# A change to a kernel

A Trainium2 kernel in Tile. Each change is traced through the code before it is run; then its result is given, and at the end why.

## The inputs

From the reference program:

~~~python
D_MODEL = 1024
BATCH = 1
SEQ = 256
DEPTH = 1
CTX_LEN = 256
GRID_W = 64
POOL_WINDOWS = (2, 4, 8, 16)
POOL_GROUPS = len(POOL_WINDOWS)
POOL_GROUP_DIM = 128
POOL_WIDTH = POOL_GROUPS * POOL_GROUP_DIM
GLA_HEADS = 4
GLA_DK = D_MODEL // 2
GLA_DV = D_MODEL
GLA_HK = GLA_DK // GLA_HEADS
GLA_HV = GLA_DV // GLA_HEADS
GLA_GATE_RANK = 16
GLA_GATE_NORMALIZER = 16.0
GLA_CHUNK = 64
N_BRANCHES = 2
IN_WIDTHS = (POOL_WIDTH, GLA_DK, GLA_DK, GLA_DV, GLA_DV, N_BRANCHES * D_MODEL, 2 * GLA_GATE_RANK)
IN_SPLITS = tuple(int(s) for s in np.cumsum(IN_WIDTHS)[:-1])
D_IN = int(sum(IN_WIDTHS))
N_GROUPS = 4
EXPERTS_PER_GROUP = 8
N_EXPERTS = N_GROUPS * EXPERTS_PER_GROUP
TOP_K_IN_GROUP = 2
D_EXPERT = D_MODEL // 2
MOD_CHUNKS = 6
EPS = 1e-6
DEPTH_2 = 2
CHUNK = 64
RMS_EPS = 1e-6
DN_WIDTH = D_MODEL // 2
DN_DHEAD = 128
DN_HEADS = DN_WIDTH // DN_DHEAD
DN_CONV = 4
SA_WIDTH = D_MODEL // 4
SA_DHEAD = 64
SA_HEADS = SA_WIDTH // SA_DHEAD
SA_DKV = SA_DHEAD
IDX_HEADS = 4
def setup_inputs(seed=0):
    out = dict(first_inputs(seed))
    for name, value in second_inputs(seed + 1).items():
        if name != "x":
            out[name + "_2"] = value
    return out
def setup_inputs(seed=0):
    import zlib
    import numpy as np
    out = dict(_drawn_inputs(seed))
    spreads = {}
    factors = {'router_grp_b': 8.0,
     'router_exp_b': 4.342,
     'hg_lb_2': 8.0,
     'hg_norm_2': 10.397,
     'gla_onorm_g': 2.914,
     'dn_norm_2': 5.892,
     'g_ffn_post_2': 3.044}
    for name, (base, spread) in spreads.items():
        noise = np.random.default_rng([zlib.crc32(name.encode()), seed]).standard_normal(out[name].shape)
        drawn = base * np.exp(spread * noise) if base else spread * noise
        out[name] = jnp.asarray(drawn.astype(out[name].dtype))
    for name, factor in factors.items():
        out[name] = (out[name] * factor).astype(out[name].dtype)
    return out
~~~

## The kernel

This version passes the check below. Parts that the changes do not touch are left out, as marked.

~~~python
import contextlib
import itertools
import numpy as _np
import concourse.bass as bass
import concourse.tile as tile
from concourse import mybir
F32 = mybir.dt.float32
F32R = mybir.dt.float32r
BF16 = mybir.dt.bfloat16
I32 = mybir.dt.int32
AF = mybir.ActivationFunctionType
OP = mybir.AluOpType
AX = mybir.AxisListType
P = 128
S = 256
D = 1024
KJ = D // P
# ... lines 18 to 22 left out
def _consts():
# ... lines 24 to 27 left out
    c["ident"] = (a == b)
    c["tri"] = same & (a <= b)
    c["ones"] = _np.ones((P, P))
# ... lines 31 to 33 left out
    for w, name in zip((2, 4, 8, 16), ("band0", "band1", "band2", "band3")):
        t = _np.arange(64)
        lo, hi = _np.clip(t - w // 2, 0, 64), _np.clip(t + w // 2, 0, 64)
        s = _np.arange(64)[:, None]
        m = ((s >= lo[None]) & (s < hi[None])) / (hi - lo)[None].astype(_np.float32) - _np.eye(64)
# ... lines 39 to 53 left out
class K:
# ... lines 55 to 60 left out
    def c(self, name):
        k = _CI[name]
        t, k = ((self.cst, k) if k < N_CONST1 else (self.cstb, k - N_CONST1) if k < N_CONST2
                else (self.cst2, k - N_CONST2))
        return t[:, k * P:(k + 1) * P]
    def wtile(self):
        return self.wst.tile([P, 2048], F32, name="w", tag="w")
    def slot(self, tag):
# ... lines 69 to 72 left out
        return self.wtile() if tag == "w" else self.t8("w8", tag) if tag in self.n8 else self.mw(tag)
    def load(self, dst, src):
        return self.nc.sync.dma_start(dst, src)
# ... lines 76 to 79 left out
    def bk(self, user="dense"):
        return self.bank(next(self.rings[user]))
# ... lines 82 to 92 left out
    def rsq(self, v, scale=1.0, tag=""):
        V, pool = self.nc.vector, self.sml
        n = v.shape[-1]
        k2 = -_np.sign(scale) * (abs(scale) / 2) ** (1 / 3)
# ... lines 97 to 99 left out
        V.tensor_scalar(t.bitcast(I32), v.bitcast(I32), 1, None, op0=OP.logical_shift_right)
# ... lines 101 to 117 left out
    def sums(self, x, tag):
# ... lines 119 to 122 left out
        self.nc.vector.tensor_scalar(v, ss[:, 0:1], ss[:, 1:2], D * EPS, op0=OP.add, op1=OP.add)
        return v
    normed0, first = None, []
    def diag(self, r, first=None):
        dg = self.sml.tile([P, P], F32, name="dg", tag="dg", bufs=2)
        ins = self.nc.vector.tensor_scalar(dg, self.c("ident"), r, None, op0=OP.mult).ins
# ... lines 129 to 132 left out
    def split(self, hi, lo, src):
        self.nc.scalar.copy(hi, src)
        with self.tc.issue_after(self.normed0) if self.normed0 else contextlib.nullcontext():
            self.nc.vector.tensor_sub(lo, src, hi.bitcast(F32))
    def hl(self, shape):
        hi = self.spl.tile([P, 1024], F32R, name="whi", tag="whi")
        lo = self.spl.tile([P, 1024], F32R, name="wlo", tag="wlo")
        n = shape[0] * shape[1]
        return [t[:, :n].rearrange("p (j c) -> p j c", j=shape[0]) for t in (hi, lo)]
    def mm(self, out, l, r, start=True, stop=True):
        return self.nc.tensor.matmul(out, l, r, start=start, stop=stop, skip_group_check=True)
# ... lines 144 to 147 left out
    def dense(self, view, pieces, X, evac, tokens=False, blocks=((0, P), (P, P)), apart=False, slot="w"):
# ... lines 149 to 152 left out
        for c0, n in pieces:
            self.load(w[:, :, o:o + n], view[:, :, c0:c0 + n])
            o += n
        if not isinstance(X, list):
            X = [X]
        accs = [self.bk() for _ in X]
        def mms(a, xh, xl, hi, lo, j0):
            for n in range(2):
                for j in range(4):
                    k = j0 + j
                    first, last = k == 0 and n == 0, k == kj - 1
                    if tokens:
                        ts = slice(n * P, (n + 1) * P)
                        self.mm3(a[:, n * S:n * S + width], xh[:, k, ts], xl[:, k, ts], hi[:, j, :], lo[:, j, :],
                                 first, last)
                    else:
                        s0, m = blocks[n]
                        self.mm3(a[:m, n * S:(n + 1) * S], hi[:, j, s0:s0 + m], lo[:, j, s0:s0 + m],
                                 xh[:, k, :], xl[:, k, :], first, last)
        parts = []
        for j0 in range(0, kj, 4):
            hi, lo = self.hl((4, width))
            self.split(hi, lo, w[:, j0:j0 + 4, :])
            if apart:
                parts.append((hi, lo, j0))
            else:
                for a, (xh, xl) in zip(accs, X):
                    mms(a, xh, xl, hi, lo, j0)
# ... lines 181 to 185 left out
    def build(self):
        tc, nc = self.tc, self.nc
        with (tc.tile_pool(name="const", bufs=1) as self.cp,
# ... lines 189 to 191 left out
              tc.tile_pool(name="ps", bufs=1, space=bass.MemoryType.PSUM) as self.psA):
            self.cst = self.cp.tile([P, N_CONST1 * P], F32, name="cst")
            self.x = self.cp.tile([P, 2, D], F32, name="x")
# ... lines 195 to 198 left out
            else:
                self.load(self.cst, self.i["consts"][:, :N_CONST1 * P])
                self.load(self.x, self.i["x"][0].rearrange("(t p) d -> p t d", t=2))
                self.ring(pre=(0, 1, 2, 3))
                with tc.tile_pool(name="v2t", bufs=1) as tp:
# ... lines 204 to 208 left out
            else:
# ... lines 210 to 213 left out
                self.load(self.out[0].rearrange("(t p) d -> p t d", t=2), self.x)
    n8 = dict(C=2, X=2, V=2, K=1, S=1)
    order1 = ("g3 h0 ga v3 start pb v2 h1 u1 v0 g0 v1 u0 m lr1 q1 k0 g2 g1 lr0 k1 h2 h3 la end q0").split()
    x_at, apart1 = 1, True
    emit1 = ("m m lr0 m lr1 q1 m v0 v1 k0 m q0 la g0 m m g1 h0 k1 v2 h1 m v3 m m m m u0 g3 m ga0 ga1 m g2 ga2 ga3 "
             "u1 h2 pb2 m h3 pb1 pb3 ga4 ga5 ga6 pb0 m ga7").split()
# ... lines 220 to 223 left out
    def block1(self):
        tc = self.tc
        with (tc.tile_pool(name="p8", bufs=1) as self.p8,
              tc.tile_pool(name="b1c", bufs=1) as self.b1p):
            self.ring(dense=(0, 1, 2), h0=(3, 4), h1=(5, 6), la=(3, 4, 5, 6), mod=(7,), out=(3, 4, 5, 6), pre=(0, 1, 2))
            with tc.tile_pool(name="g1", bufs=1) as self.gp:
# ... lines 230 to 234 left out
                    self.moe()
    def mod_tile(self, ci, j, ps, w, sm_):
        wv = self.i["w_mod"][0].rearrange("(p j) c -> p j c", j=KJ)
        self.load(w, wv[:, j, ci * 2048:(ci + 1) * 2048])
        for g in range(4):
            self.mm(ps[32 * g:32 * g + 32, :], sm_[:, j, :], w[:, g * 512:(g + 1) * 512], j == 0, j == KJ - 1)
    def mod_cols(self, msb):
        ps = self.bk("pre")
        out = ps[:, :32].rearrange("p (j n w) -> p j n w", n=2, w=2)
        cols = self.c("ident").rearrange("k (n h r) -> k h n r", n=2, h=2)
        for j in range(KJ):
# ... lines 246 to 265 stand in the diff
        T = lambda name, shape, dt=F32, tag=None, bufs=1: gp.tile([P, *shape], dt, name=name, tag=tag or name, bufs=bufs)
        h3 = lambda t: t.rearrange("p (j t) -> p j t", t=S)
        L = lambda k: self.level(k, self.order1)
        with L("start"):
            cT, n1g, mb = T("cT", (2, KJ)), T("n1g", (KJ,)), T("mb", (2, KJ))
            ld = nc.scalar.dma_start
            ld(cT[:, 0, :], i["c"][0].rearrange("(p j) -> p j", j=KJ))
            ld(cT[:, 1, :], i["c_ctx"].rearrange("(p j) -> p j", j=KJ))
# ... lines 274 to 280 stand in the diff
            V.memset(wl, 0.0)
            sm_, sg_ = T("sm_", (KJ, 32)), T("sg_", (2, KJ))
            V.memset(sm_, 0.0)
            wv = i["w_in"][0].rearrange("(p j) c -> p j c", j=KJ)
            self.table = nc.scalar.preload_act_table_set("natural_log_exp_and_others").ins
            with self.tc.issue_after(self.table):
                nc.scalar.activation(sg_, cT, AF.Exp, scale=-1.0)
            ld = nc.gpsimd.dma_start
            ld(n1g, i["norm1_g"][0].rearrange("(p j) -> p j", j=KJ))
            ld(mb, i["b_mod"][0, :2 * D].rearrange("(w p j) -> p w j", p=P, j=KJ))
            for d in range(2):
                ld(wl[:, :, 32 * d:32 * d + 16], wv[:, :, 5632 + 16 * d:5648 + 16 * d])
            ld(rows[0:4, :], i["gla_ab_f"][0].rearrange("(r c) -> r c", c=P))
            ld(rows[4:8, :], i["gla_ab_b"][0].rearrange("(r c) -> r c", c=P))
            ld(rows[8:12, :], i["pool_scale"][0].rearrange("(r c) -> r c", c=P))
            a2 = gp.tile([48, 512], F32, name="a2")
# ... lines 297 to 300 left out
            V.tensor_tensor(sm_[:, :, 0:2].rearrange("p j w -> p w j"), cT, sg_, op=OP.mult)
            psm = self.bk("mod")
            for j in range(KJ):
                self.mod_tile(0, j, psm, self.slot("XXCCKwwX"[j]), sm_)
                if j == self.x_at:
                    self.load(self.x, i["x"][0].rearrange("(t p) d -> p t d", t=2))
            self.m1 = T("m1", (512,))
            nc.gpsimd.memset(self.m1, 1.0)
            for z in (0, 256, 320, 384, 448):
                nc.gpsimd.memset(self.m1[:, z:z + 1], 0.0)
            nT = []
            for x in (ctx, self.x):
                o = h3(self.t8("nT", "V"))
                for t in range(2):
                    dg = self.diag(self.rsq(self.sums(x[:, t, :], ""), D ** 0.5))
                    for j0 in (0, 4):
                        ps = self.bk("pre")
                        for j in range(4):
                            self.mm(ps[:, j * P:(j + 1) * P],
# ... lines 320 to 326 stand in the diff
            onc = T("onc", (KJ,))
            for q in range(4):
                gq(onc[32 * q:32 * q + 32, :], i["gla_onorm_g"][0].rearrange("(p j) -> p j", j=KJ))
            self.cstb = bp.tile([P, (N_CONST2 - N_CONST1) * P], F32, name="cstb")
            gq(self.cstb, i["consts"][:, N_CONST1 * P:N_CONST2 * P])
            mc = self.mod_cols(msb)
            A, B = T("A", (2, KJ)), T("B", (2, KJ))
            with self.tc.issue_after(late):
                V.tensor_scalar(mb[:, 1, :], mb[:, 1, :], 1.0, None, op0=OP.add)
            wj = lambda n: mc[:, :, n, :].rearrange("p j w -> p w j")
            bc = lambda a: a[:, None, :].to_broadcast([P, 2, KJ])
            V.tensor_tensor(A, wj(1), bc(mb[:, 1, :]), op=OP.add)
            V.tensor_tensor(A, A, bc(n1g), op=OP.mult)
            V.tensor_tensor(B, wj(0), bc(mb[:, 0, :]), op=OP.add)
            CX = []
            for w, n, tag in ((1, nT[0], "C"), (0, nT[1], "X")):
                hi, lo = (h3(self.t8(m, tag, F32R)) for m in ("ah", "al"))
                for j in range(0, KJ, 2):
                    for q, eng in ((j, nc.scalar), (j + 1, V)):
                        a, b = A[:, w, q:q + 1], B[:, w, q:q + 1]
                        if eng is V:
                            V.tensor_scalar(n[:, q, :], n[:, q, :], a, b, op0=OP.mult, op1=OP.add)
                        else:
# ... lines 350 to 359 stand in the diff
        C, X = CX
        kall = self.t8("kall", "K").rearrange("p (h w t) -> p h w t", h=4, w=2)
        qT = T("qT", (4, S))
        vc, vx = (self.t8(n, "V").rearrange("p (t c) -> p t c", t=2) for n in ("vc", "vx"))
        sg = self.t8("sg", "S").rearrange("p (t c) -> p t c", t=2)
        lrT = gp.tile([48, 512], F32, name="lrT")
        G = dict(lrT=lrT, a2=a2, col=col, kall=kall, qT=qT, vc=vc, vx=vx, sg=sg, T=T, la={})
        wlh, wll = (l3(n, F32R) for n in ("wlh", "wll"))
        psl = self.bk()
        def lr(w):
            if w == 0:
                with self.tc.issue_after(late):
                    self.split(wlh, wll, wl)
            ah, al = CX[w]
            ts = slice(w * S, (w + 1) * S)
# ... lines 375 to 377 left out
        def k(n):
            def ev(*a):
                for w in range(2):
                    nc.scalar.copy(kall[:, 2 * n:2 * n + 2, w, :], a[w])
# ... lines 382 to 384 left out
        def v(n):
            def ev(*a):
                V.tensor_copy(vc[:, :, n * S:(n + 1) * S], a[0])
                nc.scalar.copy(vx[:, :, n * S:(n + 1) * S], a[1])
            self.dense(wv, [(1536 + 256 * n, 256)], [C, X], ev, tokens=True)
        def th(out, a, x):
            t = T("th", (2, S), bufs=2)
            with self.tc.issue_after(self.last_ln):
                nc.scalar.activation(t, a, AF.Tanh, scale=0.5)
# ... lines 394 to 408 left out
        def u(n):
            uN, pT = T("uN", (2, S)), T("pT", (2, S))
# ... lines 411 to 415 left out
            nc.scalar.copy(pT, h3(ps))
            ps = self.bk()
            for b in range(2):
                self.mm(ps[:, b * S:(b + 1) * S], pw[:, 2 * n + b, :], pT[:, b, :])
# ... lines 420 to 429 left out
        g1b = bp.tile([P, D], F32, name="g1b")
        self.g2b = bp.tile([P, D], F32, name="g2b")
        AB2 = bp.tile([P, 2, KJ], F32, name="AB2")
        self.A2, self.B2 = AB2[:, 0, :], AB2[:, 1, :]
        n2g = T("n2g", (KJ,))
        gq(n2g, i["norm2_g"][0].rearrange("(p j) -> p j", j=KJ))
        for d, c0 in ((g1b, 2 * D), (self.g2b, 5 * D)):
            gq(d, i["b_mod"][0:1, c0:c0 + D].to_broadcast([P, D]))
        for n, c0 in ((1, 3 * D), (0, 4 * D)):
            gq(AB2[:, n, :], i["b_mod"][0, c0:c0 + D].rearrange("(p j) -> p j", j=KJ))
        self.rw, self.rb = bp.tile([P, KJ, 36], F32, name="rw"), bp.tile([P, 36], F32, name="rb")
        gq(self.rw[:, :, :4], i["router_grp_w"][0].rearrange("(p j) c -> p j c", j=KJ))
        gq(self.rw[:, :, 4:], i["router_exp_w"][0].rearrange("(p j) c -> p j c", j=KJ))
        gq(self.rb[:, :4], i["router_grp_b"].to_broadcast([P, 4]))
# ... lines 444 to 467 stand in the diff
            name, n = e.rstrip("0123456789"), e[len(e.rstrip("0123456789")):]
            with L(e if e in self.order1 else name):
                steps[name](*([int(n)] if n else []))
                if e == "k0":
                    for a in later:
                        self.load(*a)
        with L("end"):
            self.router()
        with L("end"):
            oh, ol = (h3(self.t8(n, "V", F32R)) for n in ("oh", "ol"))
            for j0 in range(0, KJ, 2):
                ps = self.bk("out")
                for j in range(2):
                    for t in range(2):
                        nc.tensor.transpose(ps[:, j * S + t * P:j * S + (t + 1) * P],
                                            sg[:, t, :].rearrange("p (f j) -> p j f", j=KJ)[:, j0 + j, :], self.c("ident"))
# ... lines 484 to 488 left out
        self.gates, self.g1b = gates, g1b
        return oh, ol
    def mixer1_out(self, oh, ol):
        nc, i = self.nc, self.i
        V = nc.vector
        h3 = lambda t: t.rearrange("p (j t) -> p j t", t=S)
        gates = self.gates
        with self.level("end", self.order1):
            mh, ml = (h3(self.t8(n, "X", F32R)) for n in ("mh", "ml"))
            gv_ = i["w_gla_br"][0].rearrange("(p j) c -> p j c", j=KJ)
            for n in range(4):
                s = slice(2 * n, 2 * n + 2)
# ... lines 501 to 511 left out
            def mm(t, k, hi, lo):
                ts = slice(t * P, (t + 1) * P)
                for n in range(2):
                    cs = slice(n * 512, (n + 1) * 512)
                    self.last_mm = self.mm3(ys[t][n], mh[:, k, ts], ml[:, k, ts], hi[:, 0, cs], lo[:, 0, cs], k == 0, k == KJ - 1).ins
            late = []
            for q in range(0, KJ, 2):
                w = self.slot(self.slots_o[q // 2]).rearrange("p (j c) -> p j c", j=2)
                self.last_load = self.load(w, wv[:, q:q + 2, :]).ins
                if q in self.fetch_o and "moe" in self.stages:
                    self.wfetch(1)
                for j in range(2):
                    k = q + j
                    hi, lo = (a[:, j:j + 1, :] for a in (self.xh, self.xl)) if q == 2 else self.hl((1, D))
                    self.split(hi, lo, w[:, j:j + 1, :])
                    mm(0, k, hi, lo)
                    if q in (0, 4):
                        mm(1, k, hi, lo)
                    else:
                        late.append((1, k, hi, lo))
            for t in range(2):
# ... lines 533 to 535 left out
                for n in range(2):
                    cs = slice(n * 512, (n + 1) * 512)
                    V.tensor_tensor(ys[t][n], ys[t][n], self.g1b[:, cs], op=OP.mult)
                    self.x_done = V.tensor_tensor(self.x[:, t, cs], self.x[:, t, cs], ys[t][n], op=OP.add).ins
    def gla_decay(self, h, d, G):
        nc, T = self.nc, G["T"]
        V = nc.vector
        ps = self.bk("la")
# ... lines 544 to 546 left out
        nc.scalar.activation(tmp, ps, AF.Abs, bias=b)
        V.tensor_scalar(la, ps, b, 0.0, op0=OP.add, op1=OP.min)
        with self.tc.issue_after(self.table):
            nc.scalar.activation(tmp, tmp, AF.Exp, scale=-1.0)
        self.last_ln = nc.scalar.activation(tmp, tmp, AF.Ln, bias=1.0).ins
        V.tensor_tensor(la, la, tmp, op=OP.subtract)
        G["la"][h, d] = la
    def gla_head(self, h, G):
        nc, T = self.nc, G["T"]
        V = nc.vector
        bk = lambda: self.bk(f"h{h % 2}")
        c3 = lambda t: t.rearrange("p (n t) -> p n t", t=64)
        kh, qh, vc, vx, sg = G["kall"][:, h], G["qT"][:, h, :], G["vc"], G["vx"], G["sg"]
        hs = slice(h * S, (h + 1) * S)
        qd, ki, st = [], [], [{}, {}]
        for d in range(2):
# ... lines 563 to 568 left out
            nc.scalar.activation(dec[:, :, None], last, AF.Exp, scale=1.0 / 16)
            lb = last.to_broadcast([P, 4, 64])
# ... lines 571 to 579 left out
            nc.scalar.activation(rem, rem, AF.Exp, scale=1.0 / 16)
            V.tensor_tensor(rem, rem, kh.rearrange("p w t -> p (w t)"), op=OP.mult)
            nc.scalar.activation(qe, cum, AF.Exp, scale=1.0 / 16)
            V.tensor_tensor(qe, qe, qh, op=OP.mult)
            nc.scalar.activation(ke, cum, AF.Exp, scale=-1.0 / 16)
# ... lines 585 to 588 left out
            for t in range(4):
                nc.tensor.transpose(ps[:, t * P:(t + 1) * P], rem[:, t * P:(t + 1) * P], self.c("ident"))
            kr = T("krN", (512,), bufs=3)
            nc.scalar.copy(kr, ps)
# ... lines 593 to 596 left out
            nc.scalar.copy(s, ps[:, :S])
            order = (0, 1, 2, 3) if d == 0 else (3, 2, 1, 0)
            for n in order:
# ... lines 600 to 603 left out
                r = slice(64 * (n % 2), 64 * (n % 2) + 64)
# ... lines 605 to 609 left out
        for d in range(2):
            ps = bk()
            for t in range(2):
                ts = slice(t * P, (t + 1) * P)
# ... lines 614 to 617 left out
            V.copy_predicated(w(s), self.c(("tri", "trit")[d]).bitcast(I32)[:, None, :].to_broadcast([P, 2, P]),
                              w(ps[:, :S]))
            sc.append(s)
        V.tensor_tensor(sc[0], sc[0], sc[1], op=OP.add)
        ps = bk()
        for t in range(2):
            o = ps[:, t * S:(t + 1) * S]
            self.mm(o, sc[0][:, t * P:(t + 1) * P], vx[:, t, hs], True, False)
            for n in (2 * t, 2 * t + 1):
                r = slice(64 * (n % 2), 64 * (n % 2) + 64)
# ... lines 628 to 642 left out
    def moe_setup(self):
        nc, i, mx = self.nc, self.i, self.mx
        V = nc.vector
# ... lines 646 to 665 left out
        self.xh, self.xl = (mx.tile([P, 2, D], F32R, name=n) for n in ("xnh", "xnl"))
    def router(self):
        V = self.nc.vector
        ps = self.bk("pre")
        for j in range(KJ):
            self.mm(ps[:, :36], self.B2[:, j:j + 1].to_broadcast([P, P]), self.rw[:, j, :], j == 0, j == KJ - 1)
        V.tensor_tensor(self.rb, ps[:, :36], self.rb, op=OP.add)
        V.tensor_tensor(self.rw, self.rw, self.A2[:, :, None].to_broadcast([P, KJ, 36]), op=OP.mult)
    def wfetch(self, n=1, after=None):
        for _ in range(n):
            if self.wnext < len(self.wparts):
# ... lines 677 to 679 left out
                if src is None:
                    self.rows = w.rearrange("p (k c) -> p k c", k=2)
                    for k, r in enumerate((self.i["final_norm_g"][None, :], self.i["g_mix_pre_2"][0:1, :])):
                        self.load(self.rows[:, k, :], r.to_broadcast([P, D]))
                    self.nc.vector.tensor_tensor(self.rows[:, 1, :], self.rows[:, 0, :], self.rows[:, 1, :], op=OP.mult)
                    continue
                w = w.rearrange("p (q j c) -> p q j c", q=len(src), j=src[0].shape[1])
                with self.tc.issue_after(after) if after else contextlib.nullcontext():
                    for q, v in enumerate(src):
                        self.load(w[:, q], v)
                self.wready.append([w[:, 0, j] for j in range(w.shape[2])] if len(src) == 1 else w)
    def load_first(self):
        for w, (e, j) in self.firsts:
            self.load(w, self.wfirst[e][0][:, 2 * j:2 * j + 2, :])
    def moe(self):
        tc, nc, mx = self.tc, self.nc, self.mx
        self.phase()
        self.ring(pre=(0, 1, 2, 7), acc=(3, 4, 5, 6))
# ... lines 698 to 711 left out
    def route(self, xh, xl, cw, pos, ovw, cnt):
        tc, nc, mx = self.tc, self.nc, self.mx
        V = nc.vector
# ... lines 715 to 721 left out
        self.accs = [[self.bk("acc") for n in range(2)] for t in range(2)]
        rs, pl = [], []
        for t in range(2):
            x = self.x[:, t, :]
            xT = xTs[:, :, t * P:(t + 1) * P]
            rs.append(self.rsq(self.sums(x, "r"), D ** 0.5, "r"))
            for j0 in (0, 4):
                ps = self.bk("pre")
                with tc.issue_after(self.last_mm):
                    for j in range(4):
                        nc.tensor.transpose(ps[:, j * P:(j + 1) * P], x.rearrange("p (f j) -> p j f", j=KJ)[:, j0 + j, :],
                                            self.c("ident"))
                nc.scalar.copy(xT[:, j0:j0 + 4, :], ps.rearrange("p (j t) -> p j t", j=4))
            ps = self.bk("pre")
# ... lines 736 to 738 left out
            with tc.issue_after(self.last_mm):
                for n in range(2):
                    self.mm(self.accs[t][n], self.c("ident"), x[:, n * 512:(n + 1) * 512], True, False)
        for t in range(2):
            r, ps = rs[t], pl[t]
            with tc.issue_after(self.x_done) if not t else contextlib.nullcontext():
# ... lines 745 to 755 left out
                V.tensor_tensor(em.rearrange("p (g e) -> p g e", g=4), lg[:, 8:].rearrange("p (g e) -> p g e", g=4),
                                mk[:, :, None].to_broadcast([P, 4, 8]), op=OP.add)
# ... lines 758 to 761 left out
                ps = self.bk("pre")
                if t:
                    self.mm(ps[:, :N_EXP], self.c("ones"), sel[:, 0, :], True, False)
# ... lines 765 to 768 left out
        for t in range(2):
# ... lines 770 to 772 left out
            for j0 in (0, 4):
                js = slice(j0, j0 + 4)
# ... lines 775 to 780 left out
        V.tensor_reduce(oc, over, axis=AX.XY, op=OP.add)
        ps = self.bk("pre")
        self.mm(ps[:1, :1], oc, self.c("ones")[:, :1])
# ... lines 784 to 795 left out
        V.tensor_tensor(ovw, over, cw, op=OP.mult)
# ... lines 797 to 799 left out
    def one_hot(self, g, t, pos):
        o = self.mx.tile([P, S], F32R, name="oh", tag="oh", bufs=2)
        self.last_oh = self.nc.vector.tensor_tensor(
            o.rearrange("p (e s) -> p e s", e=4), self.iota1[:, None, :].to_broadcast([P, 4, CAP]),
            pos[:, t, 4 * g:4 * g + 4, None].to_broadcast([P, 4, CAP]), op=OP.is_equal).ins
# ... lines 805 to 809 left out
    def overflow(self, xh, xl, ovw, hT, oh):
        tc, nc, i = self.tc, self.nc, self.i
        V = nc.vector
        f4 = [w.rearrange("p j c -> p (j c)") for w, _ in self.firsts]
        tl = lambda name, w: self.mx.tile([P, w], F32, name=name)
        for j in range(KJ):
            ps = self.bk("pre")
            for t in range(2):
                for x in (xh, xl):
                    self.mm(ps[:, t * P:(t + 1) * P], x[:, t, j * P:(j + 1) * P].bitcast(F32),
                            self.c("ident"), x is xh, x is xl)
            V.tensor_scalar(hT[:, j, :], ps[:, :S], self.A2[:, j:j + 1], self.B2[:, j:j + 1], op0=OP.mult, op1=OP.add)
        cnt, col, m = tl("e", 1), tl("ocol", 2), tl("om", N_EXP)
        V.memset(cnt, 0.0)
        with tc.For_i(0, N_EXP, 1) as e:
# ... lines 825 to 828 left out
            for f in range(4):
                ps = self.bk("pre")
                for k, n in enumerate(("moe_w1", "moe_w3")):
                    v = i[n][0].rearrange("e (p j) c -> e p j c", j=KJ)
                    w = f4[1 + k].rearrange("p (j c) -> p j c", j=KJ)
                    self.load(w, v[bass.ds(e, 1), :, :, f * P:(f + 1) * P].rearrange("e p j c -> (e p) j c"))
# ... lines 835 to 839 left out
            for n in range(2):
                cs = slice(n * 512, (n + 1) * 512)
                pss = [self.bk("pre") for _ in range(2)]
                for f in range(0, 4, 2):
                    w = f4[1 + f // 2].rearrange("p (f c) -> p f c", f=2)
                    self.load(w, v[bass.ds(e, 1), :, f:f + 2, cs].rearrange("e p f c -> (e p) f c"))
# ... lines 846 to 848 left out
                for t in range(2):
                    o = f4[3][:, t * 512:(t + 1) * 512]
                    V.scalar_tensor_tensor(o, pss[t], col[:, t:t + 1], self.g2b[:, cs], op0=OP.mult, op1=OP.mult)
                    self.mm(self.accs[t][n], self.c("ident"), o, False, False)
# ... lines 853 to 858 left out
        pair, before = None, None
# ... lines 860 to 887 left out
    def weighted(self, k, t, oh, cw):
        o = self.mx.tile([P, P], F32, name="ohw", tag="ohw", bufs=2)
        two = lambda a: a.rearrange("p (e s) -> p e s", e=2)
        self.nc.vector.tensor_tensor(two(o), two(oh[:, (k % 2) * P:(k % 2 + 1) * P].bitcast(F32)),
                                     cw[:, t, 2 * k:2 * k + 2, None].to_broadcast([P, 2, CAP]), op=OP.mult)
        return o
    def gather(self, xh, xl, oh, xg=None):
        nc, V = self.nc, self.nc.vector
        A, B = self.A2, self.B2
        if xg is None:
            xg = self.mx.tile([P, KJ, S], F32, name="xg", tag="xg")
        pss = [self.bk("pre") for _ in range(KJ // 2)]
        for t in range(2):
            for j in range(KJ):
# ... lines 902 to 904 left out
                if t and j % 2:
                    ps = pss[j // 2]
                    V.tensor_scalar(xg[:, j - 1, :], ps[:, :S], A[:, j - 1:j], B[:, j - 1:j], op0=OP.mult, op1=OP.add)
                    nc.scalar.activation(xg[:, j, :], ps[:, S:], AF.Identity, scale=A[:, j:j + 1], bias=B[:, j:j + 1])
        return xg
    def up(self, pr, xg, ohw):
        nc, V, mx = self.nc, self.nc.vector, self.mx
        h = []
        for _ in range(2):
            ps = self.bk("pre")
# ... lines 915 to 927 left out
        V.tensor_tensor(hid, hid, h[1], op=OP.mult)
# ... lines 929 to 931 left out
    def turn(self, sh, PT, pw, ohw):
        nc, V = self.nc, self.nc.vector
        ps = self.bk("pre")
        for j in range(4):
            nc.tensor.transpose(ps[:, j * P:(j + 1) * P], sh[:, :512].rearrange("s (p j) -> s j p", j=4)[:, j, :],
                                self.c("ident"))
        nc.scalar.copy(sh[:, 512:].rearrange("p (j s) -> p j s", j=4), ps.rearrange("p (j s) -> p j s", j=4))
        ps = self.bk("pre")
        for t in range(2):
            nc.tensor.transpose(ps[:, t * P:(t + 1) * P], ohw[t], self.c("ident"))
# ... lines 942 to 945 left out
    def down2(self, sh, PT, pw, ohw):
        hT = sh[:, 512:].rearrange("p (j s) -> p j s", j=4)
        ys = [self.bk("pre") for _ in range(2)]
# ... lines 949 to 955 left out
    def add(self, c, width, ps, sh, PT, pw, ohw, last=False):
        cs = slice(c * width, (c + 1) * width)
        n, o = divmod(c * width, 512)
        yg = sh[:, o if last else n * 512:][:, :width]
        self.nc.vector.scalar_tensor_tensor(yg, ps[:, :width], pw, self.g2b[:, cs], op0=OP.mult, op1=OP.mult)
        if c == 0:
            self.yhl = [self.spl.tile([P, 1024], F32R, name="wlo", tag="wlo") for _ in range(2)]
        yh, yl = (a[:, cs] for a in self.yhl)
        self.split(yh, yl, yg)
# ... lines 965 to 968 left out
    def down_last(self, *pair):
# ... lines 970 to 972 left out
        for c in range(5):
            if c < 4:
                pss.append(self.bk("pre"))
# ... lines 976 to 983 left out
    def gains(self, n):
        cs = slice(n * 512, (n + 1) * 512)
# ... lines 986 to 988 left out
        for t in range(2):
            self.nc.vector.tensor_tensor(self.x[:, t, cs], self.accs[t][n], self.rows[:, 1, cs], op=OP.mult)
        for t in range(2):
            self.square(self.accs[t][n], self.s1[t][:, n:n + 1])
    def finish(self):
        nc = self.nc
        self.tail = []
        for t in range(2):
            for j0 in (0, 4):
                ps = self.bank((0, 1, 2, 7)[2 * t + j0 // 4])
                for j in range(4):
                    nc.tensor.transpose(ps[:, j * P:(j + 1) * P],
                                        self.x[:, t, :].rearrange("p (f j) -> p j f", j=KJ)[:, j0 + j, :], self.c("ident"))
                self.tail.append((t, j0, ps))
        for t in range(2):
            for n in range(2):
                cs = slice(n * 512, (n + 1) * 512)
                nc.vector.tensor_tensor(self.x[:, t, cs], self.accs[t][n], self.rows[:, 0, cs], op=OP.mult)
                self.square(self.x[:, t, cs], self.s2[t][:, n:n + 1])
    def tail_factors(self, t):
        V = self.nc.vector
        a, b = self.s1[t], self.s2[t]
        V.tensor_scalar(a[:, 0:1], a[:, 0:1], a[:, 1:2], D * EPS, op0=OP.add, op1=OP.add)
        V.tensor_scalar(b[:, 0:1], b[:, 0:1], b[:, 1:2], None, op0=OP.add)
        V.scalar_tensor_tensor(b[:, 0:1], a[:, 0:1], EPS, b[:, 0:1], op0=OP.mult, op1=OP.add)
        return self.rsq(b[:, 0:1], D ** 0.5, "s")
    def scale_x(self):
        for t in range(2):
            r = self.rsq(self.s1[t][:, 0:1], D ** 0.5, "r")
            for n in range(2):
                cs = slice(n * 512, (n + 1) * 512)
                with self.tc.issue_after(self.normed0) if self.normed0 else contextlib.nullcontext():
                    self.nc.vector.tensor_scalar(self.x[:, t, cs], self.x[:, t, cs], r, None, op0=OP.mult)
    order = ("gates v1 z1 v0 chunks cq q1 hg q0 bq cf inv out z0 sp1 rest sp0 k0 ci qi k1 cg").split()
    emit = ("k0 k1 qi bq sp0 ci inv v1 v0 q1 q0 rest cq z0 z1 chunks cg sp1 hg").split()
    banks = dict(dense=(0, 1), delta=(2, 3, 4), hgrn=(5, 6), sparse=(7,), out=(0, 1, 6, 7), pre=(2, 3))
    plain, lates = 1, (5, 6)
    order2, emit2 = order, emit
    def vec2_load(self, tp):
        i, gq = self.i, self.nc.gpsimd.dma_start
        self.rows2 = []
        for l in range(2):
            rows = tp.tile([54, P], F32, name=f"rows2{l}")
            gq(rows[0:48, :], i["dn_conv_2"][l].rearrange("k (n c) -> (k n) c", c=P))
            gq(rows[48:49, :], i["dn_norm_2"][l:l + 1, :])
            for q in range(2):
                gq(rows[49:50, 64 * q:64 * q + 64], i["hg_norm_2"][l:l + 1, :])
            gq(rows[50:54, :], i["hg_lb_2"].rearrange("l (n c) -> (l n) c", c=P))
# ... lines 1037 to 1041 left out
            gq(al0[:, :4], i["dn_a_log_2"][l:l + 1, :].to_broadcast([P, 4]))
            gq(al0[:, 4:], i["dn_dt_bias_2"][l:l + 1, :].to_broadcast([P, 4]))
            self.rows2.append((rows, fr, al0))
    def vec2(self):
        nc, i, vp = self.nc, self.i, self.v2p
        self.v2 = []
        for l in range(2):
            v = {}
            rows, fr, al0 = self.rows2[l]
            ps = self.bk("pre")
            nc.tensor.transpose(ps[:, :54], rows, self.c("ident")[:54, :54])
            for q in range(2):
                nc.tensor.transpose(ps[:, 64 + 66 * q:130 + 66 * q], fr[q], self.c("ident")[:66, :66])
            col = vp.tile([P, 54], F32, name=f"col{l}")
            nc.scalar.copy(col, ps[:, :54])
            fc = vp.tile([P, 132], F32, name=f"fc{l}")
            nc.scalar.copy(fc, ps[:, 64:196])
# ... lines 1059 to 1063 left out
            nc.scalar.copy(al[:, 4:], al0[:, 4:])
            v["a"], v["dt"] = al[:, :4], al[:, 4:]
            lb = vp.tile([P, 2, 2], F32, name=f"lb{l}")
            if l == 0:
                e = vp.tile([P, 2, 2], F32, name="lbe")
                m = vp.tile([P, 2], F32, name="lbm")
                hl = col[:, 50:54].rearrange("p (l n) -> p l n", l=2)
                nc.vector.tensor_tensor(m, hl[:, 0, :], hl[:, 1, :], op=OP.max)
                nc.vector.tensor_tensor(e, hl, m[:, None, :].to_broadcast([P, 2, 2]), op=OP.subtract)
# ... lines 1073 to 1075 left out
                nc.vector.tensor_tensor(e, e, m[:, None, :].to_broadcast([P, 2, 2]), op=OP.mult)
# ... lines 1077 to 1082 left out
    def row(self, name, l):
        t = self.tmp("g")
        self.load(t, self.i[name][l:l + 1, :].to_broadcast([P, D]))
        return t
    def post_norm(self, t, ys, g):
        V = self.nc.vector
# ... lines 1089 to 1094 left out
        V.tensor_scalar(v, ss[:, 0:1], ss[:, 1:2], D * EPS, op0=OP.add, op1=OP.add)
        r = self.rsq(v, D ** 0.5, "a")
        for n in range(2):
            cs = slice(n * 512, (n + 1) * 512)
            V.scalar_tensor_tensor(self.x[:, t, cs], pg[:, cs], r, self.x[:, t, cs], op0=OP.mult, op1=OP.add)
    def pre_norm(self, t, g, hu):
        xg = self.tmp("xg")
        for n in range(2):
            cs = slice(n * 512, (n + 1) * 512)
            self.nc.vector.tensor_tensor(xg[:, cs], self.x[:, t, cs], g[:, cs], op=OP.mult)
        self.norm_T(t, xg, hu)
    def norm_T(self, t, xg, hu):
        nc = self.nc
        xj = xg.rearrange("p (f j) -> p j f", j=KJ)
        for j0 in (0, 4):
            ps = self.bk("pre")
            for j in range(4):
                nc.tensor.transpose(ps[:, j * P:(j + 1) * P], xj[:, j0 + j, :], self.c("ident"))
            self.put_T(t, j0, ps, hu)
    def put_T(self, t, j0, ps, hu):
        self.nc.scalar.copy(hu[:, j0:j0 + 4, t * P:(t + 1) * P], ps.rearrange("p (j t) -> p j t", j=4))
    def norm_scale(self, t, r, hh, hl, hu, rb):
        nc, V = self.nc, self.nc.vector
        ts = slice(t * P, (t + 1) * P)
        ps = self.bk("pre")
        self.mm(ps[:, :P], self.c("ones"), self.diag(r, t))
        nc.scalar.copy(rb[:, ts], ps[:, :P])
        os = self.spl.tile([P, 1024], F32R, name="whi", tag="whi").bitcast(F32).rearrange("p (j t) -> p j t", j=KJ)
        for j0 in (0, 4):
            o = os[:, j0:j0 + 4, :]
            V.tensor_tensor(o, hu[:, j0:j0 + 4, ts], rb[:, None, ts].to_broadcast([P, 4, P]), op=OP.mult)
            nc.scalar.copy(hh[:, j0:j0 + 4, ts], o)
            V.tensor_tensor(hl[:, j0:j0 + 4, ts], o, hh[:, j0:j0 + 4, ts].bitcast(F32), op=OP.subtract)
# ... lines 1128 to 1162 left out
                with tc.tile_pool(name="pre", bufs=1) as pp:
# ... lines 1164 to 1214 left out
    def down(self, view, order, dh, dl, post, l, pre, ln, late_):
# ... lines 1216 to 1219 left out
        def mm(t, k, hi, lo):
            ts = slice(t * P, (t + 1) * P)
            for n in range(2):
                cs = slice(n * 512, (n + 1) * 512)
                self.mm3(ys[t][n], dh[:, k, ts], dl[:, k, ts], hi[:, 0, cs], lo[:, 0, cs],
                         k == order[0], k == order[-1])
        tail = []
        for q in range(0, len(order), 2):
            w = self.wtile().rearrange("p (j c) -> p j c", j=2)
            self.load(w, view[:, order[q]:order[q] + 2, :])
            for j in range(2):
                k = order[q + j]
                late = q + j >= len(order) - late_
                if late and q + j < len(order) - 2:
                    hi, lo = (a.bitcast(F32R)[:, None, :] for a in self.late())
                else:
                    hi, lo = self.hl((1, D))
# ... lines 1237 to 1256 left out
    def conv(self, out, ps, taps, raw=None):
# ... lines 1258 to 1267 left out
    def mixer(self, l, mp, hh, hl, hu, rb):
        nc, v = self.nc, self.v2[l]
        V = nc.vector
# ... lines 1271 to 1275 left out
        T = lambda name, shape, dt=F32, tag=None, bufs=1: mp.tile([P, *shape], dt, name=name, tag=tag or name, bufs=bufs)
        X = (hh, hl)
        other = "AB"[self.side == "A"]
        wv = self.i["w_in_2"][l].rearrange("(p j) c -> p j c", j=KJ)
        ident = self.c("ident")
# ... lines 1281 to 1315 left out
        def load(n, u):
            def ev(a):
                for b in range(2):
                    c = 2 * u + b
                    self.conv(qkv[n][:, c, :], a[:, b, :],
                              [v["conv"][:, k, 4 * n + c:4 * n + c + 1] for k in range(4)],
                              T("raw", (S,), bufs=2) if b else None)
                x = qkv[n][:, 2 * u:2 * u + 2, :]
                self.silu2(T, x, x)
            self.dense(wv, [(512 * n + 256 * u, 256)], X, ev)
        oh, ol = (self.big(n, other) for n in ("oh", "ol"))
        sz, sg = T("sz", (2, 512)), T("sg", (2, S))
        qi, bq, cq, ci = (T(n, (2, S)) for n in ("qi", "bq", "cq", "ci"))
# ... lines 1329 to 1332 left out
        steps = dict(
# ... lines 1334 to 1343 left out
            ci=lambda: self.dense(wv, [(3276, 256)], X, lambda a: nc.scalar.copy(ci, a), tokens=True),
# ... lines 1345 to 1363 left out
        nc, V = self.nc, self.nc.vector
# ... lines 1365 to 1373 left out
        V.scalar_tensor_tensor(ga, ga, 0.0, gb, op0=OP.max, op1=OP.add)
        V.scalar_tensor_tensor(ga, ga, -1.0, v["a"][:, None, :].to_broadcast([P, 2, 4]), op0=OP.mult, op1=OP.mult)
        nc.scalar.activation(bt, baN[:, :, :4], AF.Exp, scale=-1.0)
        V.tensor_scalar(bt, bt, 1.0, None, op0=OP.add)
        V.reciprocal(bt, bt)
        ps = self.bk("delta")
# ... lines 1380 to 1407 left out
        ps = self.bk("delta")
        for t in range(2):
            for h in range(4):
                nc.tensor.matmul(ps[:, 4 * t + h:4 * t + h + 1], sq[:, h, t * P:(t + 1) * P], self.c("ones")[:, :1],
                                 start=True, stop=True, skip_group_check=True)
        return ps[:, :8]
    def delta_inverse(self, T, kT, gt):
        nc, V = self.nc, self.nc.vector
        ident = self.c("ident")
        hv = lambda a: a.rearrange("p (h c) -> p h c", h=4)
        E = gt["E"]
        ps = self.sumsq(T, kT)
# ... lines 1420 to 1470 left out
    def delta_rest(self, T, qkv, gt, dn):
        nc, V = self.nc, self.nc.vector
        ident = self.c("ident")
# ... lines 1474 to 1502 left out
        ps = self.sumsq(T, qT)
# ... lines 1504 to 1523 left out
        V = nc.vector
# ... lines 1525 to 1564 left out
        nc, V = self.nc, self.nc.vector
# ... lines 1566 to 1574 left out
        ps = self.bk("delta")
        for h in range(4):
            nc.tensor.transpose(ps[:, h * P:(h + 1) * P], o_[:, t, h, :], self.c("ident"))
# ... lines 1578 to 1582 left out
    def sparse(self, t, T, bq, kk2, vN, qi, ki2, wi, oh, ol):
        nc = self.nc
        V = nc.vector
# ... lines 1586 to 1611 left out
        mx, sm_ = T("mx", (4, 1), bufs=2), T("smx", (4, 1), bufs=2)
        V.tensor_reduce(mx, rl, axis=AX.X, op=OP.max, negate=True)
# ... lines 1614 to 1622 left out
                nc.tensor.transpose(ps[:, h * P:(h + 1) * P], rl[:, h, kt * P:(kt + 1) * P], self.c("ident"))
# ... lines 1624 to 1635 left out
        nc, V = self.nc, self.nc.vector
# ... lines 1637 to 1641 left out
        nc.scalar.activation(cf, cf, AF.Exp, scale=-1.0)
# ... lines 1643 to 1646 left out
        V.tensor_tensor_scan(fl(B), self.m1, fl(cf), 0.0, op0=OP.mult, op1=OP.add)
# ... lines 1648 to 1650 left out
        V = nc.vector
# ... lines 1652 to 1691 left out
        V.tensor_tensor(ck(ke), last.to_broadcast([P, 2, 4, 64]), ck(B), op=OP.subtract)
# ... lines 1693 to 1695 left out
        V.tensor_tensor(qs, qs, cq, op=OP.mult)
# ... lines 1697 to 1722 left out
        ps = self.bk("hgrn")
# ... lines 1724 to 1731 left out
        ps = self.bk("hgrn")
# ... lines 1733 to 1760 left out
~~~

## The check

Each version is built for the chip and then run in the instruction-level simulator with its race detector on. The run must end, and the outputs must be finite and agree with the reference within bounds. A version can fail by a data race, a semaphore race, a deadlock, NaN or inf, wrong values, a read of memory that it has not written, or a refusal by the build. The simulator fills memory that was never written with NaN and refuses most reads of bytes that still belong to an earlier tile. Tile gives a tile its slot at its first write; tiles of one tag take their slots in the order in which the code first writes them, while other ready work may be reordered; a deadlock over slots is found when the kernel is built. The race detector takes semaphore waits and drains, with what follows from them, as order. Queue order serves between TensorE's matmuls and transposes, except in the row-tile case below; on another engine it does not order a compute instruction's write after an earlier compute instruction's read, whatever the distance. It also counts as data races, when nothing orders them, two engines on one PSUM bank and 32-partition quadrant, reads included; two matmuls from different row tiles of one tiling mode into one bank and quadrant; and two Pool instructions in which different Q7 cores both read or both write the same 16 partitions, the cores being counted from each operand's start partition. A wait on an engine's compute instruction covers its earlier compute instructions. Most reads of SBUF or PSUM bytes last written under another tensor's name are refused, padding included.

## Change 1, to the kernel above

~~~diff
--- before.py
+++ after.py
@@ -246,20 +246,17 @@
             for h in range(2):
                 self.mm(out[64 * h:64 * h + 64, j], msb.rearrange("k (q j) -> k j q", j=KJ)[:, j, :], cols[:, h, :, 0:2])
         return out
-    def mod_row(self, msb, g0, dst, scale):
-        V = self.nc.vector
-        hi, lo = (a[:, 0, :] for a in self.hl((1, 512)))
-        self.split(hi, lo, msb)
+    def sum_row(self, acc, dst):
         for h in range(2):
-            r = 32 * (g0 + h)
-            ps = self.bk("pre")
-            l = self.idr[:, r:r + 1].to_broadcast([P, P])
-            self.mm(ps, l, hi, True, False)
-            self.mm(ps, l, lo, False, True)
-            d = dst[:, h * 512:(h + 1) * 512]
-            V.tensor_tensor(d, ps, d, op=OP.add)
-            if scale != 1.0:
-                V.tensor_scalar(d, d, scale, None, op0=OP.mult)
+            cs = slice(h * 512, (h + 1) * 512)
+            ps = self.bk("mod")
+            self.mm(ps, self.c("ones"), acc[:, cs])
+            self.nc.vector.tensor_tensor(dst[:, cs], ps, dst[:, cs], op=OP.add)
+    def sum_cols(self, acc, dst):
+        ps = self.bk("mod")
+        for j in range(KJ):
+            self.mm(ps[:, j:j + 1], acc.rearrange("p (q j) -> p j q", j=KJ)[:, j, :], self.c("ones")[:, :1])
+        self.nc.vector.tensor_tensor(dst, ps[:, :KJ], dst, op=OP.add)
     def mixer1(self):
         nc, i, gp, bp = self.nc, self.i, self.gp, self.b1p
         V = nc.vector
@@ -274,7 +271,7 @@
             ctx = self.t8("ctx", "S").rearrange("p (t d) -> p t d", t=2)
             self.load(ctx, i["ctx"][0].rearrange("(t p) d -> p t d", t=2))
             ld(self.cst, i["consts"][:, :N_CONST1 * P])
-            rows = gp.tile([16, P], F32, name="rows")
+            rows = T("rows", (2, S), tag="pT")[:16, 0, :P]
             V.memset(rows, 0.0)
             l3 = lambda n, dt=F32: T(n, (512,), dt, tag="la", bufs=8)[:, :384].rearrange("p (j c) -> p j c", j=KJ)
             wl = l3("wl")
@@ -320,7 +317,7 @@
                                     x[:, t, :].rearrange("p (f j) -> p j f", j=KJ)[:, j0 + j, :], dg)
                         nc.scalar.copy(o[:, j0:j0 + 4, t * P:(t + 1) * P], ps.rearrange("p (j t) -> p j t", j=4))
                 nT.append(o)
-            msb = T("msb", (512,))
+            msb = T("msb", (D,))[:, :512]
             late = nc.scalar.copy(msb, psm).ins
             later = []
             gq = lambda *a: later.append(a)
@@ -350,10 +347,8 @@
                             eng.activation(n[:, q, :], n[:, q, :], AF.Identity, scale=a, bias=b)
                     self.split(hi[:, j:j + 2, :], lo[:, j:j + 2, :], n[:, j:j + 2, :])
                 CX.append((hi, lo))
-            self.idr = T("idr", (P,), F32R)
             col = T("col", (16,))
             with self.tc.issue_after(late):
-                nc.scalar.copy(self.idr, self.c("ident"))
                 ps = self.bk("pre")
                 nc.tensor.transpose(ps[:, :16], rows, self.c("ident")[:16, :16])
                 V.tensor_copy(col, ps[:, :16])
@@ -444,24 +439,30 @@
         gq(self.rb[:, 4:], i["router_exp_b"].to_broadcast([P, N_EXP]))
         mods = itertools.count()
         md = {}
-        def cols(dst, mc, n):
-            V.tensor_tensor(dst, mc[:, :, n, 0], dst, op=OP.add)
+        def close(ci):
+            if ci in (2, 5):
+                self.sum_row(md["acc"], g1b if ci == 2 else self.g2b)
+            else:
+                self.sum_cols(md["acc"], self.B2 if ci == 3 else self.A2)
+            if ci == 4:
+                V.scalar_tensor_tensor(self.A2, self.A2, 1.0, n2g, op0=OP.add, op1=OP.mult)
         def m():
             n = next(mods)
-            ci, j = 1 + n // KJ, n % KJ
+            ci, j = 2 + n // 4, 2 * (n % 4)
             if j == 0:
-                md["ps"] = self.bk("mod")
-            self.mod_tile(ci, j, md["ps"], self.wtile(), sm_)
-            if j == KJ - 1:
-                s = T("msb", (512,))
-                nc.scalar.copy(s, md["ps"])
-                if ci == 1:
-                    self.mod_row(s, 0, g1b, 1.0)
-                    cols(self.B2, self.mod_cols(s), 1)
+                if n:
+                    close(ci - 1)
+                md["acc"] = T("macc", (D,), tag="msb")
+            acc, w = md["acc"], self.wtile().rearrange("p (j c) -> p j c", j=2)
+            self.load(w, i["w_mod"][0].rearrange("(p j) c -> p j c", j=KJ)[:, j:j + 2, ci * D:(ci + 1) * D])
+            for q in range(2):
+                f = sm_[:, j + q, 0:1]
+                if j + q == 0:
+                    V.tensor_scalar(acc, w[:, q, :], f, None, op0=OP.mult)
                 else:
-                    self.mod_row(s, 2, self.g2b, 1.0)
-                    cols(self.A2, self.mod_cols(s), 0)
-                    V.scalar_tensor_tensor(self.A2, self.A2, 1.0, n2g, op0=OP.add, op1=OP.mult)
+                    V.scalar_tensor_tensor(acc, w[:, q, :], f, acc, op0=OP.mult, op1=OP.add)
+            if n == 15:
+                close(ci)
         steps = dict(k=k, q=q, v=v, g=g, ga=ga, u=u, pb=pb, lr=lr, m=m, h=lambda h: self.gla_head(h, G),
                      la=lambda: [self.gla_decay(h, d, G) for h in range(4) for d in range(2)])
         for e in self.emit1:
~~~

### Trace

1. The hunks, in order.
- Hunk 1: `mod_row` goes; `sum_row` and `sum_cols` arrive, both on ring "mod" (bank 7), with fp32 matmuls against `ones`.
- Hunk 2: `rows` becomes a `[:16, 0, :P]` view of a `[P, 2, S]` tile with tag "pT", bufs=1.
- Hunk 3: `msb` grows to `[P, D]`, of which 512 columns are used; tag "msb", bufs=1.
- Hunk 4: `self.idr` and its ScalarE copy go.
- Hunk 5: `m()` accumulates chunks 2 to 5 of `w_mod` on VectorE into `macc` (tag "msb"), from tiles of tag "w"; `close` reduces over partitions.

2. Count of `m` calls. `emit1` holds "m m lr0 m lr1 q1 m v0 v1 k0 m q0 la g0 m m" (7), then "g1 h0 k1 v2 h1 m v3 m m m m u0 g3 m" (13), then "ga0 ga1 m g2 ga2 ga3 u1 h2 pb2 m h3 pb1 pb3 ga4 ga5 ga6 pb0 m ga7" (16). So n runs 0 to 15.
- n=0: ci=2, j=0, no close, first `macc`.
- n=3: ci=2, j=6, rows 6 and 7.
- n=4: ci=3, j=0, `close(2)`.
- n=8: `close(3)`. n=12: `close(4)`.
- n=15: ci=5, j=6, `close(5)`.
All four chunks are closed once, each before `md["acc"]` is rebound.

3. Values. The old code took columns `ci*2048`, with ci=1 giving g1b from groups 0 and 1 (2D to 3D) and B2 from `n=1` (3D to 4D); ci=2 gave A2 (4D) and g2b (5D). The new mapping is 2→g1b, 3→B2, 4→A2, 5→g2b, which agrees with the bias loads at `2 * D`, `3 * D`, `4 * D`, `5 * D`. Row `p*8+j` of `w_mod` is scaled by `sm_[p, j, 0]`, and `cT[:, 0, :]` is loaded with the same "(p j)" split from `c`. `acc[p, c]` is the sum over j; `ones.T @ acc` sums over p onto all partitions. In `sum_cols`, view j is `acc[:, q*8+j]`, so `ps[q, j]` is column `q*8+j`, the "(p j)" layout of AB2. The arithmetic is the same sum.

4. Who writes the destinations before the first read? `g1b`, `g2b`, `AB2` and `n2g` are loaded through `gq`, which appends to `later`; the list is flushed after step "k0". In `emit1` four `m` calls (n=0 to 3) come before k0, and the fifth (n=4, `close(2)`) directly after it. So `V.tensor_tensor(dst[:, cs], ps, dst[:, cs], op=OP.add)` is traced after the load of `g1b`, and Tile draws the dependency. The margin is one step, and it holds.

5. Tag "pT", one slot. `V.memset(rows, 0.0)` is the first write; three DMAs fill rows 0 to 11; the last read is `nc.tensor.transpose(ps[:, :16], rows, ...)` under level "start". The memset covers all 16×128 elements that the transpose reads. The next tile of the tag is `pT` in `u(0)`, written by `nc.scalar.copy(pT, h3(ps))`. Does the release of `rows` depend on `u`? It needs the Pool DMAs, `cst` and a "pre" bank, none of which follows from `u`. No cycle forms; `pT` is written whole before it is read.

6. Tag "msb", one slot. The first `msb` is written by `nc.scalar.copy(msb, psm)` and read by `self.mod_cols(msb)` through a view of its 512 written columns only: `"k (q j) -> k j q"` gives 64 columns per j. Its release precedes `macc` 0. Each `macc` is fully written by the `tensor_scalar` at `j + q == 0` over all 1024 columns, so no byte of an earlier tile is read. `macc` k+1 waits for the matmuls of `close`, traced just before it.

7. Can the slots deadlock? The `w` tile of n=0 is held until `macc` 0 has its slot, which needs `mod_cols`, which needs `psm`, which needs two tag "w" tiles ("XXCCKwwX", j=5 and 6). Those two are written first in code order, so they get slots first. At n=4 the `w` tile waits for `macc` 1, which waits for `sum_row`'s matmuls. The h=1 matmul needs bank 7 after the h=0 VectorE add, which needs `g1b`. That load goes into a `bp` tile and needs no "w" slot. It is issued on the sync queue; the scheduler places a load of a "w" tile only when a slot has been released by instructions already scheduled, so the queue order has no cycle. At n=8 and n=12 the closes need only AB2 and `n2g`, from the same flush. The old code had the same shape of chain one level later, but the check here rests on the edges listed: every one points backwards in code order. The pool depth of `wst` is left out.

8. PSUM bank 7. `sum_row`: each matmul has `start=True` and writes `[128, 512]` fp32, exactly one bank. `sum_cols`: eight matmuls into columns 0 to 7, each with `start=True`. The Trainium skill, "PSUM — Partial Sum Buffer", states that such a matmul clears the written-bits of the bank but not the data; nothing accumulates here, so earlier columns keep their values, and `ps[:, :KJ]` reads only the eight written columns. All are full 128-row matmuls, so no row-tile conflict arises. Is there a TensorE write against a VectorE read of bank 7? `psm` is read by ScalarE before `msb` is released, which precedes every use of bank 7 in `m`. For h=1 the matmul overwrites the bytes that the h=0 add reads, a write-after-read that Tile tracks. The body of `bank` is left out.

9. Operand legality. `self.c("ones")` and `acc` are both F32, so the matmul dtypes match; `ones` is among the early constants as listed, though the split `N_CONST1` is left out; `cstb` is in the same flush in any case. The stationary operand in `sum_cols` has step 8 elements and 128 columns from partition 0. Each VectorE add takes one PSUM input only. `scalar_tensor_tensor(acc, w[:, q, :], f, acc, ...)` has both SBUF inputs and the pointer scalar starting at partition 0, and is exactly in place. Consecutive VectorE operations on `acc` are read-after-write pairs that Tile synchronises.

10. Removed `idr`. Its definition, its ScalarE copy and its one printed use in `mod_row` go together; no other printed line names it, and the omitted lines cannot be examined. The `issue_after(late)` block keeps the transpose and the `col` copy. Removing the copy removes no wait that another instruction needs, since Tile derives waits per access.

11. Space. In pool g1: "msb" grows by 2048 B, `rows` frees 512 B, `idr` frees 512 B; net +1024 B per partition. The total cannot be formed from the printed lines.

12. Later readers. `router()` reads B2 and A2 after the emit loop, and `g1b` and `g2b` are read later still, all after their closes.

13. Weighing. No fault is certain on the printed lines. The riskiest new access is the read of `g1b` in `close(2)` at n=4, closed by `if e == "k0": ... self.load(*a)` one step earlier. Remaining risks are the extra 1 KiB of SBUF and slot scheduling in omitted code. The forecast is a pass.

Verdict before the run: it passes the check (chance of passing: 77 in 100).

### Result

The version passed the check. It also gave the right result on a Trainium2 chip.

## Why change 1 passed

A near version read memory that it had not written, or went out of bounds:

~~~text
RuntimeError: Attempt to read data for sbuf tensor g1b_369 (id: 77) accessed memory that's uninitialized
~~~

From that version to this one:

~~~diff
--- before.py
+++ after.py
@@ -440,8 +440,17 @@
         mods = itertools.count()
         md = {}
+        def close(ci):
+            if ci in (2, 5):
+                self.sum_row(md["acc"], g1b if ci == 2 else self.g2b)
+            else:
+                self.sum_cols(md["acc"], self.B2 if ci == 3 else self.A2)
+            if ci == 4:
+                V.scalar_tensor_tensor(self.A2, self.A2, 1.0, n2g, op0=OP.add, op1=OP.mult)
         def m():
             n = next(mods)
             ci, j = 2 + n // 4, 2 * (n % 4)
             if j == 0:
+                if n:
+                    close(ci - 1)
                 md["acc"] = T("macc", (D,), tag="msb")
             acc, w = md["acc"], self.wtile().rearrange("p (j c) -> p j c", j=2)
@@ -453,11 +462,6 @@
                 else:
                     V.scalar_tensor_tensor(acc, w[:, q, :], f, acc, op0=OP.mult, op1=OP.add)
-            if j == KJ - 2:
-                if ci in (2, 5):
-                    self.sum_row(acc, g1b if ci == 2 else self.g2b)
-                else:
-                    self.sum_cols(acc, self.B2 if ci == 3 else self.A2)
-                if ci == 4:
-                    V.scalar_tensor_tensor(self.A2, self.A2, 1.0, n2g, op0=OP.add, op1=OP.mult)
+            if n == 15:
+                close(ci)
         steps = dict(k=k, q=q, v=v, g=g, ga=ga, u=u, pb=pb, lr=lr, m=m, h=lambda h: self.gla_head(h, G),
                      la=lambda: [self.gla_decay(h, d, G) for h in range(4) for d in range(2)])
~~~

The tightest place is the first read of `g1b`. Its bias row is only queued by `gq(d, i["b_mod"][0:1, c0:c0 + D].to_broadcast([P, D]))`, which appends to `later`; the loads are issued under `if e == "k0": for a in later: self.load(*a)`. In `emit1` four `m` steps precede k0 ("m m lr0 m lr1 q1 m v0 v1 k0 m"), that is n=0 to 3.

The near version reduced under `if j == KJ - 2:`. With `j = 2 * (n % 4)`, j is 6 at n=3, ci=2, so `sum_row` ran `tensor_tensor(dst[:, cs], ps, dst[:, cs], op=OP.add)` on `g1b` before its load was traced. The message names `g1b_369` as uninitialized; it does not name the reading instruction, but this add is the only printed read of `g1b` traced before the load, and it is the read that the diff moves.

The rule comes from the code: dependencies follow trace order, so a read traced before the load is not ordered after it. This version closes chunk 2 under `if n: close(ci - 1)` at n=4, the step directly after k0, and the last chunk under `if n == 15: close(ci)`. B2, A2, `n2g` and `g2b` are read at n=8, 12, 12 and 15, also after the flush. The near version on a chip: not run; the add would likely lose the modulation term.

The trace in hindsight. Step 4 decided it: four `m` calls before k0, `close(2)` at the fifth, a margin of one step. The near run confirms that this was the fragile edge. The counts of step 2 (7, 13, 16) and the +1024 B of step 11 recount correctly.

The result settles the doubts on SBUF space, slot deadlock on tags "msb", "pT" and "w", and a remaining use of `idr`. Steps that rested on left-out lines or a guess: 7 (depth of `wst`, how the scheduler places "w" loads), 8 (body of `bank`), 9 (`N_CONST1`), 10 (omitted uses of `idr`), 11 (no total).

To carry over. When a change moves a read-modify-write of a tile whose initial load is deferred to a named step of an emit list, count the list by hand and confirm that the first such read is traced after the step that issues the load.
